# Gated recurrent layer, paged attention layer and squared-ReLU MLPs with layer norms

A Trainium2 kernel in raw Bass, and a series of changes to it. Each change is traced through the code, then its result is given.

The kernel runs 320 prompt and sample tokens through a recurrent layer with matrix state, an attention layer over a paged key-value cache, two MLPs and four layer norms. The sync engine loads weights through the four `raw` buffers; the scalar engine rounds each tile into `WH`, the vector engine puts the remainder into `WL`, and activations are split alike into `XH`/`XL` and `HH`/`HL`. For each of eight chunks a dense tile adds three matmuls into a PSUM bank, which the scalar or vector engine then empties. The engines run separate programs, and only counting semaphores order them: `s_hi` and `s_lo` for splits, `s_mm` for finished tiles, `s_ev` for emptied banks, `s_xh` and `s_xl` for activation chunks. On one engine, `own` makes the engine wait for its own last instruction.

## The inputs

The reference program's inputs, by name, type and shape:

~~~text
x_prompt: float32 [1, 256, 1024]
x_sample: float32 [8, 8, 1024]
state_C: float32 [1, 8, 8, 64, 128]
state_n: float32 [1, 8, 8, 64]
state_m: float32 [1, 8, 8]
cache_k: float32 [80, 128, 8, 128]
cache_v: float32 [80, 128, 8, 128]
page_table: int32 [8, 8]
w_in_a: float32 [1, 1024, 3088]
b_gate_a: float32 [1, 16]
w_out_a: float32 [1, 1024, 1024]
w_q_b: float32 [1, 1024, 1024]
w_out_b: float32 [1, 1024, 1024]
w_kv: float32 [1024, 2048]
w_up: float32 [2, 1024, 4096]
w_down: float32 [2, 4096, 1024]
ln_g: float32 [2, 2, 1024]
ln_b: float32 [2, 2, 1024]
~~~

## The kernel

This version passes the check below. Parts that the changes do not touch are left out, as marked.

~~~python
import numpy as np
import concourse.bass as bass
from concourse import mybir
from contextlib import ExitStack
F32 = mybir.dt.float32
F32R = mybir.dt.float32r
I32 = mybir.dt.int32
ALU = mybir.AluOpType
ACT = mybir.ActivationFunctionType
AX = mybir.AxisListType
DM = 1024
NC8 = DM // 128
TP, TS = 256, 64
T = TP + TS
RING = 12
NB, LS = 8, 8
H = 8
DK = 64
PAGES = 8
PG = 128
NPG = NB * PAGES
BIG = 1.0e30
ALPHA = 4.0 ** 0.25
EPS = 1e-5
QSCALE = 128.0 ** -0.5
Q_QK, Q_V, Q_O, Q_WOA, Q_MLP0, Q_WK, Q_WV, Q_WQ, Q_WOB, Q_MLP1, N_QUADS = 0, 1, 2, 3, 4, 12, 13, 14, 15, 16, 24
SIDE_BY_SIDE = (Q_MLP0, Q_WK, Q_MLP1)
UPS = [Q_MLP0 + 2 * g for g in range(4)] + [Q_MLP1 + 2 * g for g in range(4)]
ACT_QUADS = sorted([Q_QK, Q_V, Q_O, Q_WK, Q_WV, Q_WQ] + UPS)
NT = 8 * N_QUADS
RAW, SPL = 4, 4
SLOPES = [2.0 ** -(h + 1) for h in range(H)]
def constants():
# ... lines 34 to 56 left out
    key = np.tile(np.arange(PAGES * PG) - PAGES * PG, (128, 1)).astype(np.float32)
# ... lines 58 to 64 left out
    n = np.tile(np.arange(4) + 1.0, (128, 2)).astype(np.float32)
# ... lines 66 to 72 left out
def bcast(ap, axis, n):
    v = ap.unsqueeze(axis)
    shape = list(v.shape)
    shape[axis] = n
    return v.to_broadcast(shape)
class Own:
    def __init__(self, eng, sem):
        self.eng, self.sem, self.n, self.shift = eng, sem, 0, 0
    def __call__(self, ins):
        self.n += 1
        ins.then_inc(self.sem, 1)
        self.eng.wait_ge(self.sem, self.shift + self.n)
def evac(t):
    q = t // 8
    mine = q in ACT_QUADS
    before = sum(1 for x in range(q) if (x in ACT_QUADS) == mine)
    return (0 if mine else 1), 8 * before + t % 8 + 1
def build(nc, x_prompt, x_sample, state_C, state_n, state_m, cache_k, cache_v, page_table,
# ... lines 91 to 94 left out
    with ctx:
        at = [nc.sbuf_base + (-nc.sbuf_base) % 64]
        top = nc.sbuf_usable_end
        def put(name, shape, dt=F32, where=at):
            size = 4 * int(np.prod(shape[1:]))
            t = nc.alloc_sbuf_tensor_at(name, shape, dt, offset=where[0])
            where[0] += size + (-size) % 32
            assert where[0] <= top, (name, where[0], top)
            return t
        raw2_at = at[0] + 2 * 8192
        raw = [put(f"raw{i}", [128, 8, 256]) for i in range(RAW)]
        WH = [put(f"w_hi{i}", [128, 8, 128], F32R) for i in range(SPL)]
        WL = [put(f"w_lo{i}", [128, 8, 128], F32R) for i in range(SPL)]
        X = put("x", [128, NC8, T])
        xh_at = at[0]
        XH = put("x_hi", [128, NC8, T], F32R)
        XL = put("x_lo", [128, NC8, T], F32R)
        qk_at = [at[0]]
        hh_at = at[0]
        HH = put("h_hi", [128, NC8, T], F32R)
        HL = put("h_lo", [128, NC8, T], F32R)
        QA = put("q_attn", [128, H, T], F32, qk_at)
        KA = put("k_attn", [128, H, T], F32, qk_at)
        VT = put("v_tok", [128, 3, DM])
        FR = [put(f"fm{i}", [128, T]) for i in range(2)]
        fs_at = at[0]
        FS = [put(f"sq{i}", [128, T]) for i in range(2)]
        A1 = put("sum_x", [128, T])
        A2 = put("sum_xx", [128, T])
        SQ = put("xx", [128, T])
# ... lines 125 to 141 left out
        E = [put(f"decay{i}", [128, 448], F32, a) for i in range(2)]
        W = [put(f"weight{i}", [128, 448], F32, a) for i in range(2)]
        wsK = put("wsk", [128, 3, 512], F32, a)
        wgraw = put("wg_raw", [128, 8, 16], F32, ewk)
        WGH = put("wg_hi", [128, 8, 128], F32R, ewk)
        WGL = put("wg_lo", [128, 8, 128], F32R, ewk)
# ... lines 148 to 159 left out
        CQ = put("state_times_q", [128, 4, 128], F32, cq_at)
# ... lines 161 to 166 left out
        R = [put(f"row{i}", [8, T], F32, a) for i in range(6)]
# ... lines 168 to 176 left out
        KT = [put(f"k_turned{i}", [128, H, 256], F32, b_) for i in range(2)]
        pt_at = [phase]
        PT = [put(f"probs_turned{i}", [128, 16, 128], F32, pt_at) for i in range(2)]
# ... lines 180 to 189 left out
        L = [put(f"logits{i}", [128, 2, PAGES * PG], F32, b_) for i in range(2)]
        PL = [put(f"p_logit{i}", [128, 384], F32, pr) for i in range(2)]
        PTt = [put(f"p_turned{i}", [128, 384], F32, pr) for i in range(2)]
        pst = put("p_stats", [128, 8 * 8], F32, pr)
        ON = []
# ... lines 195 to 198 left out
        KO = [put(f"turned{i}", [128, 3, 128], F32, ko_at) for i in range(2)]
# ... lines 200 to 202 left out
        QZ = [put("q_padded0", [128, H, 4, 32], F32, b_), put("q_padded1", [128, H, 4, 32], F32, free_at)]
        PTo.insert(0, put("own_turned0", [64, 2, 128], F32, b_))
        PO = put("own_probs", [128, 2, 2, 64], F32, b_)
        sm = put("soft_small", [128, 2, 56], F32, b_)
        AT = put("attn_prompt", [128, H, TP], F32, b_)
        AO = put("attn_sample", [128, H, TS], F32, b_)
        ps = [ctx.enter_context(nc.psum_tensor(f"ps{i}", [128, 512], F32)) for i in range(8)]
        def sem(name):
            return ctx.enter_context(nc.semaphore(name))
# ... lines 212 to 254 left out
        SCORE_BANK = (4, 7, 5, 6)
        TURN_BANK = (2, 3, 0, 2)
        def dense_bank(t):
            return ps[9 - t % 8] if t % 8 in (2, 3) and t // 8 in SIDE_BY_SIDE else ps[t % 2]
        def c_bank(j, half):
            return ps[6 - 2 * (j % 2) + half]
        def soft(G):
            return sm[:, G, 0:8], sm[:, G, 8:10], sm[:, G, 10:20]
        def page_banks(P):
            return (2, 3) if P >= 6 and P % 2 else (0, 1)
        block = ctx.enter_context(nc.Block())
        def lhs_k(w):
            return w.rearrange("(k p) n -> p k n", p=128)
        win = w_in_a[0]
        def wsrc(u):
            q, j = u // 4, u % 4
            c = 256 * j
            w, c0 = {Q_QK: (win, 0), Q_V: (win, 1024), Q_O: (win, 2048), Q_WOA: (w_out_a[0], 0),
                     Q_WK: (w_kv, 0), Q_WV: (w_kv, 1024), Q_WQ: (w_q_b[0], 0), Q_WOB: (w_out_b[0], 0)}[q]
            return lhs_k(w[:, c0 + c:c0 + c + 256])
        @block.sync
        def _(sp):
            def load_unit(u, src, more=0):
                if isinstance(more, int) and u < RAW:
                    pass
                else:
                    sp.wait_ge(s_lo, 2 * (u - RAW) + 2 + 2 * more)
                sp.dma_start(raw[u % RAW][:, :, :], src).then_inc(s_raw[u % RAW], 16)
# ... lines 283 to 294 left out
            load_unit(3, wsrc(3))
            sp.dma_start(lnN[0:32, :], ln_g.rearrange("l w (c p) -> (l w c) p", p=128)).then_inc(s_ln, 16)
            sp.dma_start(lnN[32:64, :], ln_b.rearrange("l w (c p) -> (l w c) p", p=128)).then_inc(s_ln, 16)
            sp.dma_start(n0[:, :], state_n[0].rearrange("b h k -> b (h k)")).then_inc(s_n0, 16)
            sp.dma_start(table[:, :], page_table.rearrange("b p -> (b p)").unsqueeze(0)).then_inc(s_tab, 16)
            for j in range(4):
                for h2 in range(2):
                    sp.dma_start(C0[64 * h2:64 * h2 + 64, j, :, :],
                                 state_C[0, :, 2 * j + h2].rearrange("b k v -> k b v")).then_inc(s_c0, 16)
            for u in range(4, 16):
                load_unit(u, wsrc(u))
# ... lines 306 to 313 left out
            for u in range(4 * Q_WK, 4 * Q_WK + 4):
                load_unit(u, wsrc(u))
            sp.wait_ge(s_co, 16 * 8)
            sp.wait_ge(s_po, 16 * 4)
            sp.dma_start(cat[:, :], c_attn).then_inc(s_at, 16)
# ... lines 319 to 355 left out
        def _(pe):
            mm = nc.tensor.matmul
            def dense(t, hi, lo, chunk_ready=None, turn=0, ev_shift=0):
                if t >= 2 and not (t % 8 == 3 and t // 8 in SIDE_BY_SIDE):
                    e, n = evac(t - 2)
                    pe.wait_ge(s_ev[e], n + ev_shift)
                pe.wait_ge(s_lo, t + 1 + 16 * turn)
                out = dense_bank(t)[:, 0:T]
                for k in range(8):
                    if chunk_ready is not None:
                        pe.wait_ge(*chunk_ready(k))
                    mm(out, WH[t % SPL][:, k, :], hi[:, k, :], start=(k == 0), stop=False)
                    mm(out, WH[t % SPL][:, k, :], lo[:, k, :], start=False, stop=False)
                    last = mm(out, WL[t % SPL][:, k, :], hi[:, k, :], start=False, stop=(k == 7))
                last.then_inc(s_mm, 1)
            def dense3(t0, hi, lo, chunks, turn=0, ev_shift=0):
                for i in range(2):
                    e, n = evac(t0 + i - 2)
                    pe.wait_ge(s_ev[e], n + ev_shift)
                for k in range(8):
                    pe.wait_ge(s_xl, chunks + k + 1)
                    for i in range(3):
                        t = t0 + i
                        if k == 0:
                            pe.wait_ge(s_lo, t + 1 + 16 * turn)
                        out = dense_bank(t)[:, 0:T]
                        mm(out, WH[t % SPL][:, k, :], hi[:, k, :], start=(k == 0), stop=False)
# ... lines 383 to 386 left out
            def turn3(bank, src):
                nc.tensor.transpose(bank[:, 0:128], src[:, 0:128], ident)
                nc.tensor.transpose(bank[:, 128:256], src[:, 128:256], ident)
                return nc.tensor.transpose(bank[0:64, 256:384], src[:, 256:320], ident)
            pe.wait_ge(s_base, 16)
            pe.wait_ge(s_x, 32)
            for n in range(8):
                if n >= 2:
                    pe.wait_ge(s_xf, n - 1)
                c = slice(128 * n, 128 * n + 128)
                bank = ps[2 + n % 2]
                nc.tensor.transpose(bank[:, 0:128], VT[:, 0, c], ident)
                nc.tensor.transpose(bank[:, 128:256], VT[:, 1, c], ident)
                nc.tensor.transpose(bank[:, 256:320], VT[0:64, 2, c], ident[0:64, 0:64]).then_inc(s_xt, 1)
            pe.wait_ge(s_ln, 32)
            nc.tensor.transpose(ps[4][:, 0:64], lnN[:, :], ident[0:64, 0:64]).then_inc(s_lnt, 1)
            pe.wait_ge(s_gl, 1)
            for k in range(8):
                pe.wait_ge(s_xl, k + 1)
                mm(ps[5][:, 0:T], WGH[:, k, :], XH[:, k, :], start=(k == 0), stop=False)
                mm(ps[5][:, 0:T], WGH[:, k, :], XL[:, k, :], start=False, stop=False)
                last = mm(ps[5][:, 0:T], WGL[:, k, :], XH[:, k, :], start=False, stop=(k == 7))
            last.then_inc(s_gp, 1)
            for n in range(8):
                dense(8 * Q_QK + n, XH, XL)
            pe.wait_ge(s_n0, 16)
            for j in range(4):
                last = nc.tensor.transpose(ps[7][:, 352 + 8 * j:360 + 8 * j], n0[:, 128 * j:128 * j + 128],
                                           ident[0:8, 0:8])
            pe.wait_ge(s_ws, 1)
            for i in range(3):
                w = 128 if i < 2 else 64
                nc.tensor.transpose(ps[7][0:w, 8 * i:8 * i + 8], R[4][:, 128 * i:128 * i + w], ident[0:8, 0:8])
                nc.tensor.transpose(ps[7][0:w, 24 + 8 * i:32 + 8 * i], R[5][:, 128 * i:128 * i + w], ident[0:8, 0:8])
            pe.wait_ge(s_aex, 2)
            nc.tensor.transpose(ps[7][0:8, 48:56], ael, ident[0:8, 0:8])
            for j in range(4):
                s = sel[:, (8 + j) * 128:(9 + j) * 128]
# ... lines 425 to 427 left out
            def state_times_q():
                pe.wait_ge(s_c0, 16 * 8)
                pe.wait_ge(s_aqz, 1)
                for j in range(4):
                    for bb in range(4):
                        for h2 in range(2):
                            for half in range(2):
                                b, row = 4 * half + bb, 64 * h2 + 32 * half
                                last = mm(ps[2 + 4 * h2][row:row + 32, 128 * j:128 * j + 128],
                                          aqZ[64 * h2:64 * h2 + 64, j, b, :], C0[64 * h2:64 * h2 + 64, j, b, :],
                                          start=(j == 0 and bb == 0), stop=True, skip_group_check=True)
                last.then_inc(s_cq, 1)
            for n in range(8):
                if n == 6:
                    state_times_q()
                dense(8 * Q_V + n, XH, XL)
                if n >= 1:
                    pe.wait_ge(*((s_ev[0]), evac(8 * Q_V + n - 1)[1]))
                    if n >= 3:
                        pe.wait_ge(s_vc, n - 2)
                    turn3(ps[4 + (n - 1) % 2], FR[(n - 1) % 2]).then_inc(s_vt, 1)
            pe.wait_ge(s_ev[0], evac(8 * Q_V + 7)[1])
            pe.wait_ge(s_vc, 6)
            turn3(ps[4 + 7 % 2], FR[7 % 2]).then_inc(s_vt, 1)
            pe.wait_ge(s_ml, 32)
            pe.wait_ge(s_col, 1)
            for h in range(H):
                j, r = h // 2, slice(64 * (h % 2), 64 * (h % 2) + 64)
                hs = sel[:, 128 * h:128 * h + 128]
                S, MB, EM, DEN, NUM = ps[2], ps[3], ps[4], ps[5], ps[6 + h % 2]
# ... lines 458 to 460 left out
                if h >= 1:
                    pe.wait_ge(s_W, h)
                mm(MB[:, 0:T], hs, R[2][:, :], start=True, stop=True)
                mm(S[:, 0:256], kT[r, j, 0:128], qT[r, j, 0:256], start=True, stop=True)
# ... lines 465 to 472 left out
                w = W[h % 2]
                pe.wait_ge(s_W, h + 1)
                c = slice(128 * h, 128 * h + 128)
                def weighted(dst, v0, v1, v2):
                    mm(dst[:, 0:256], v0, w[:, 0:256], start=True, stop=True)
                    mm(dst[:, 128:256], v1, w[:, 256:384], start=False, stop=True, skip_group_check=True)
                    mm(dst[:, 256:320], v2, w[:, 384:448], start=False, stop=True, skip_group_check=True)
# ... lines 480 to 485 left out
                    pe.wait_ge(s_hg, h - 1)
                weighted(NUM, VT[:, 0, c], VT[:, 1, c], VT[:, 2, c])
                mm(NUM[:, 256:320], CQ[r, j, :], ident[r, r], start=False, stop=True, skip_group_check=True)\
                    .then_inc(s_num, 1)
            def state_step(n):
                if n < 2:
                    pe.wait_ge(s_num, H)
                    for i in (2 * n, 2 * n + 1):
                        if i >= 2:
                            pe.wait_ge(s_wk, 2 * i - 2)
                        turn3(ps[2 + i % 2], kT[:, i, :]).then_inc(s_kt, 1)
                if n == 2:
                    pe.wait_ge(s_wk, 8)
                    pe.wait_ge(s_hg, H)
                    for h in range(H):
                        o = ps[3][64 * (h % 2):64 * (h % 2) + 64, 128 * (h // 2):128 * (h // 2) + 128]
                        for q in range(2):
                            mm(o, wsK[:, q, 64 * h:64 * h + 64], VT[:, q, 128 * h:128 * h + 128],
                               start=(q == 0), stop=(q == 1), skip_group_check=True)
                    for q in range(2):
                        mm(ps[4][0:1, :], ones[:, 0:1], wsK[:, q, :], start=(q == 0), stop=(q == 1))
                    mm(ps[5][0:8, :], bmask[0:64, :], wsK[0:64, 2, :], start=True, stop=True).then_inc(s_np, 1)
                if 3 <= n < 7:
                    j = n - 3
                    pe.wait_ge(s_vm, 2 * j + 2)
                    if j == 1:
                        pe.wait_ge(s_nadd, 2)
                    for half in range(2):
                        if j >= 2:
                            pe.wait_ge(s_cadd, 2 * j - 3 + half)
                        rows = slice(32 * half, 32 * half + 32)
                        for c in range(4):
                            h, k0 = 2 * j + c // 2, 128 * j + 32 * c
                            last = mm(c_bank(j, half)[32 * c:32 * c + 32, :], wsK[rows, 2, k0:k0 + 32],
                                      Vm[rows, h, :, :].rearrange("p b v -> p (b v)"), start=True, stop=True,
                                      skip_group_check=True)
                        last.then_inc(s_cp, 1)
            for n in range(8):
                dense(8 * Q_WOA + n, HH, HL, (lambda k: (s_hl, k + 1)) if n == 0 else None)
                state_step(n)
            def ln_stats(l):
                if l == 0:
                    pe.wait_ge(s_nadd, 2)
                q = (Q_WOA, Q_WK - 1, Q_WOB, N_QUADS - 1)[l]
                pe.wait_ge(s_st, l + 1)
                mm(ps[2][:, 0:T], ones, A1[:, :], start=True, stop=False)
                mm(ps[3][:, 0:T], ones, A2[:, :], start=True, stop=False)
                pe.wait_ge(s_ev[1], evac(8 * q + 7)[1])
                mm(ps[2][:, 0:T], ones, X[:, 7, :], start=False, stop=True).then_inc(s_lnp, 1)
                pe.wait_ge(s_sq7, l + 1)
                mm(ps[3][:, 0:T], ones, FS[0][:, :], start=False, stop=True).then_inc(s_lnp, 1)
            def mlp(q0, xl0, hl0):
                up0, dn0 = 8 * q0, 8 * q0 + 8
                def down(g):
                    for n in range(8):
                        dense(dn0 + n, HH, HL, (lambda k: (s_hl, hl0 + k + 1 + 8 * g)) if n == 0 else None, g, 8 * g)
                dense3(up0, XH, XL, xl0)
                for n in range(3, 8):
                    dense(up0 + n, XH, XL)
                down(0)
                with pe.Fori(1, 4) as g:
                    for n in range(8):
                        dense(up0 + n, XH, XL, None, g, 8 * g)
                    down(g)
# ... lines 550 to 552 left out
            def kv_turn(i):
# ... lines 554 to 560 left out
                if i >= 2:
                    pe.wait_ge(*((s_tc, i - 1) if i < 10 else (s_tv, i - 9)))
                turn3(ps[4 + i % 2], src).then_inc(s_tp, 1)
            dense3(8 * Q_WK, XH, XL, 16)
# ... lines 565 to 572 left out
            def p_scores(h):
                if h >= 1:
                    pe.wait_ge(s_pmx, h)
                pe.wait_ge(s_ev[0], evac(8 * Q_WQ + h)[1])
                mm(ps[2][:, 0:128], QA[:, h, 0:128], KA[:, h, 0:128], start=True, stop=True)
                mm(ps[2][:, 128:384], QA[:, h, 128:256], KA[:, h, 0:256], start=True, stop=True).then_inc(s_pS, 1)
            def p_turn(h):
# ... lines 580 to 584 left out
                nc.tensor.transpose(ps[3][:, 128:256], pl[:, 128:256], ident)
                nc.tensor.transpose(ps[3][:, 256:384], pl[:, 256:384], ident).then_inc(s_pT, 1)
            def p_out(h):
                pe.wait_ge(s_pTc, h + 1)
# ... lines 589 to 620 left out
            def own_scores():
# ... lines 622 to 629 left out
                last.then_inc(s_own, 1)
            def score_pair(pair):
                G, bb, r = pair // 16, pair // 4 % 4, pair % 4
                pe.wait_ge(s_kA, 2 * pair + 2)
                pe.wait_ge(s_kD, 2 * pair + 2)
                if pair % 16 == 0:
                    pe.wait_ge(s_qz, G + 1)
# ... lines 637 to 639 left out
                if pair in (16, 18):
                    pe.wait_ge(s_Lr, 2 + pair - 16)
                for a_ in range(2):
                    for j in range(4):
# ... lines 644 to 664 left out
            def o_bank(G, bb):
                return ps[4 + 2 * G + bb // 2]
            def own_values(G):
                pe.wait_ge(s_ptc, 5 * G + 1)
                pe.wait_ge(s_Lr, 6 if G == 0 else 8)
                for bb in range(4):
                    for a_ in range(2):
# ... lines 672 to 710 left out
            for G in range(2):
                probs_turn(G)
                own_values(G)
                for bb in range(4):
                    page_values(G, bb)
                    if G == 1 and bb == 0:
                        out_turn(0)
            out_turn(1)
            for n in range(8):
                dense(8 * Q_WOB + n, XH, XL, (lambda k: (s_xl, 24 + k + 1)) if n == 0 else None)
            ln_stats(2)
            mlp(Q_MLP1, 32, 40)
            ln_stats(3)
            for n in range(8):
                pe.wait_ge(s_t, 15 + n // 2 + 1)
                pe.wait_ge(s_F, n // 2 + 1)
                if n >= 2:
                    pe.wait_ge(s_tc, 8 + n - 1)
                turn3(ps[4 + n % 2], X[:, n, :]).then_inc(s_tp, 1)
        @block.scalar
        def _(act):
            A = nc.scalar.activation
            own = Own(act, s_a)
            def split(t, turn=0):
                u = t // 2
                if t % 2 == 0:
                    act.wait_ge(s_raw[u % RAW], 16 * (u // RAW + 1) + 32 * turn)
                if t >= SPL:
                    act.wait_ge(s_mm, t - SPL + 1 + 16 * turn)
                A(WH[t % SPL][:, :, :], raw[u % RAW][:, :, 128 * (t % 2):128 * (t % 2) + 128], ACT.Copy)\
                    .then_inc(s_hi, 1)
            def tile(t, turn=0):
                act.wait_ge(s_mm, t + 1 + 16 * turn)
                return dense_bank(t)[:, 0:T]
            act.wait_ge(s_gw, 16)
            act.wait_ge(s_gz, 1)
            A(WGH[:, :, 0:8], wgraw[:, :, 0:8], ACT.Copy)
            A(WGH[:, :, 32:40], wgraw[:, :, 8:16], ACT.Copy).then_inc(s_gh, 1)
            for n in range(8):
                act.wait_ge(s_xf, n + 1)
                A(XH[:, n, :], X[:, n, :], ACT.Copy).then_inc(s_xh, 1)
                if n in (3, 5):
                    split((n - 3) // 2)
            split(2)
            split(3)
            def rows_log():
                act.wait_ge(s_gabs, 1)
                own(A(R[2][:, :], R[2][:, :], ACT.Exp, scale=-1.0))
                A(R[2][:, :], R[2][:, :], ACT.Ln, bias=1.0).then_inc(s_gln, 1)
            def rows_exp():
                act.wait_ge(s_mt, 1)
# ... lines 762 to 790 left out
            def h_rounded(h):
                act.wait_ge(s_hg, h + 1)
                A(HH[:, h, :], hg[:, :], ACT.Copy).then_inc(s_hh, 1)
            def abs_den(h):
                act.wait_ge(s_den, h + 1)
                if h >= 2:
                    act.wait_ge(s_hg, h - 1)
                A((A1, A2)[h % 2][:, :], ps[5][:, 0:T], ACT.Abs).then_inc(s_abs, 1)
# ... lines 799 to 822 left out
            def store(dst, src):
                act.dma_start(dst, src, allow_slow_non_contiguous=True).then_inc(s_out, 16)
                outs[0] += 1
            for n in range(8):
                t = 8 * Q_WOA + n
                split(t + 4)
                if n == 3:
                    act.wait_ge(s_np, 1)
                    A(npr[:, :], ps[4][0:1, :], ACT.Copy)
                    A(Wst[:, :], ps[3][:, :], ACT.Copy).then_inc(s_nadd, 1)
                    act.wait_ge(s_nadd, 2)
                    for h2 in range(2):
                        act.dma_start(p_C[0, 0].rearrange("(j t) k v -> t k j v", t=2)[h2],
                                      Wst[64 * h2:64 * h2 + 64, :].rearrange("p (j v) -> p j v", j=4)).then_inc(s_po, 16)
                    act.dma_start(p_n[0, 0].rearrange("h k -> (h k)").unsqueeze(0), npr[:, :]).then_inc(s_po, 16)
                    act.dma_start(s_n[0].rearrange("b h k -> b (h k)"), nout[:, :]).then_inc(s_po, 16)
                if n == 2:
                    act.wait_ge(s_nm, 1)
                    store(p_m[0, 0:1, :].rearrange("a h -> h a"), mnew[:, 0:1])
                    store(s_m[0].rearrange("b h -> h b"), mnew[:, 1:9])
            def ln(l, last=False):
                q = (Q_WOA, Q_WK - 1, Q_WOB, N_QUADS - 1)[l]
                act.wait_ge(s_ev[1], evac(8 * q + 7)[1])
                A(FS[0][:, :], X[:, 7, :], ACT.Square).then_inc(s_sq7, 1)
                act.wait_ge(s_var, l + 1)
                own(A(rs[:, :], var[:, :], ACT.Ln))
                A(rs[:, :], rs[:, :], ACT.Exp, scale=-0.5).then_inc(s_rs, 1)
                if not last:
                    for n in range(2):
                        act.wait_ge(s_t, 5 * l + n + 1)
                        A(XH[:, n, :], X[:, n, :], ACT.Copy).then_inc(s_xh, 1)
                for m in range(0 if last else 1, 4):
                    n = 2 * m + 1
                    act.wait_ge(s_t, 5 * l + m + 2 - last)
                    ins = A(X[:, n, :], X[:, n, :], ACT.Identity, bias=lnT[:, 32 + 8 * l + n:33 + 8 * l + n],
                            scale=lnT[:, 8 * l + n:8 * l + n + 1])
                    if last:
                        ins.then_inc(s_F, 1)
                    else:
                        own(ins)
                        A(XH[:, n - 1:n + 1, :], X[:, n - 1:n + 1, :], ACT.Copy).then_inc(s_xh, 2)
            def mlp(q0):
                with act.Fori(0, 4) as g:
                    mlp_round(8 * q0, q0, g, 8)
            def mlp_last(q0):
                with act.Fori(0, 3) as g:
                    mlp_round(8 * q0, q0, g, 8)
                mlp_round(8 * q0, q0, 3, 4)
            def mlp_round(up0, q0, g, splits):
                sq0 = 8 * UPS.index(q0)
                for n in range(8):
# ... lines 874 to 877 left out
                    A(FR[n % 2][:, :], o, ACT.Relu).then_inc(s_ev[0], 1)
                    split(t + 4, g)
                    act.wait_ge(s_sq, sq0 + n + 1 + 8 * g)
                    A(HH[:, n, :], FS[n % 2][:, :], ACT.Copy).then_inc(s_hh, 1)
                for n in range(splits):
                    split(up0 + 8 + n + 4, g)
            ln(0)
            for j in range(4):
                act.wait_ge(s_cadd, 2 * j + 2)
                for h2 in range(2):
                    act.dma_start(s_C[0, :, 2 * j + h2].rearrange("b k v -> k b v"),
                                  C0[64 * h2:64 * h2 + 64, j, :, :]).then_inc(s_co, 16)
            mlp(Q_MLP0)
            ln(1)
            act.wait_ge(s_po, 16 * 4)
            act.wait_ge(s_out, 16 * outs[0])
            def kv_out(i):
                act.wait_ge(s_tp, i + 1)
# ... lines 896 to 919 left out
            def p_exp(h):
                act.wait_ge(s_pmx, h + 1)
                pl, st = PL[h % 2], pst[:, 8 * h:8 * h + 8]
                A(pl[:, 0:128], pl[:, 0:128], ACT.Exp, bias=st[:, 0:1], accum_out=st[:, 2:3])
                A(pl[:, 128:384], pl[:, 128:384], ACT.Exp, bias=st[:, 1:2], accum_out=st[:, 3:4]).then_inc(s_pex, 1)
            def p_copy(h):
                act.wait_ge(s_pT, h + 1)
                if h >= 2:
                    act.wait_ge(s_pV, h - 1)
                A(PTt[h % 2][:, :], ps[3][:, 0:384], ACT.Copy).then_inc(s_pTc, 1)
# ... lines 930 to 953 left out
            def k_copy(P):
                act.wait_ge(s_used, P + 1)
                if P >= 4:
                    act.wait_ge(s_sc, P // 2 - 1)
                A(KT[P // 2 % 2][:, 0:4, 128 * (P % 2):128 * (P % 2) + 128],
                  ps[page_banks(P)[0]][:, :].rearrange("p (h t) -> p h t", h=4), ACT.Copy).then_inc(s_kA, 1)
# ... lines 960 to 1008 left out
            for n in range(8):
                A(XH[:, n, 0:TP], AT[:, n, :], ACT.Copy).then_inc(s_xhp, 1)
            out_copy(1)
            act.wait_ge(s_ao, 2)
            for n in range(8):
                A(XH[:, n, TP:T], AO[:, n, :], ACT.Copy).then_inc(s_xh, 1)
            for n in range(8):
                split(8 * Q_WOB + n + 4)
# ... lines 1017 to 1034 left out
        def _(dve):
            V = nc.vector
            own = Own(dve, s_d)
            def split(t, turn=0):
                dve.wait_ge(s_hi, t + 1 + 16 * turn)
                V.tensor_tensor(WL[t % SPL][:, :, :], raw[(t // 2) % RAW][:, :, 128 * (t % 2):128 * (t % 2) + 128],
                                WH[t % SPL][:, :, :].bitcast(F32), ALU.subtract).then_inc(s_lo, 1)
            V.memset(VT[64:128, 2, :], 0.0)
            V.memset(WGH[:, :, :].bitcast(F32), 0.0)
            V.memset(WGL[:, :, :].bitcast(F32), 0.0).then_inc(s_gz, 1)
            def x_rest(n):
                dve.wait_ge(s_xf, n + 1)
                dve.wait_ge(s_xh, n + 1)
                V.tensor_tensor(XL[:, n, :], X[:, n, :], XH[:, n, :].bitcast(F32), ALU.subtract).then_inc(s_xl, 1)
            for n in range(8):
                dve.wait_ge(s_xt, n + 1)
                V.tensor_copy(X[:, n, :], ps[2 + n % 2][:, 0:T]).then_inc(s_xf, 1)
                if n >= 1:
                    x_rest(n - 1)
                if n == 3:
                    dve.wait_ge(s_gh, 1)
                    dve.wait_ge(s_gz, 1)
                    V.tensor_tensor(WGL[:, :, 0:8], wgraw[:, :, 0:8], WGH[:, :, 0:8].bitcast(F32), ALU.subtract)
                    V.tensor_tensor(WGL[:, :, 32:40], wgraw[:, :, 8:16], WGH[:, :, 32:40].bitcast(F32),
                                    ALU.subtract).then_inc(s_gl, 1)
            x_rest(7)
            for t in range(3):
                split(t)
            dve.wait_ge(s_lnt, 1)
            V.tensor_copy(lnT[:, :], ps[4][:, 0:64]).then_inc(s_lnc, 1)
            dve.wait_ge(s_gp, 1)
            for w in W:
# ... lines 1067 to 1070 left out
            starts = slice(TP, T, LS)
            V.tensor_scalar(R[0][:, :], ps[5][0:8, 0:T], bg[0:8, 0:1], None, ALU.add)
            own(V.tensor_scalar(R[1][:, :], ps[5][32:40, 0:T], bg[32:40, 0:1], None, ALU.add))
            V.scalar_tensor_tensor(R[2][:, :], R[1][:, :], -1.0, R[1][:, :], ALU.mult, ALU.max).then_inc(s_gabs, 1)
            dve.wait_ge(s_gln, 1)
# ... lines 1076 to 1082 left out
            own(V.tensor_tensor_scan(R[2][:, :], neg, R[0][:, :], 0.0, ALU.add, ALU.max))
            V.tensor_tensor(R[1][:, :], R[3][:, :], R[2][:, :], ALU.add).then_inc(s_mt, 1)
            V.tensor_scalar(R[5][:, 0:TP], R[4][:, 0:TP], R[2][:, TP - 1:TP], None, ALU.subtract)
            V.tensor_tensor(R[5][:, TP:T].rearrange("p (b t) -> p b t", t=LS),
                            R[4][:, TP:T].rearrange("p (b t) -> p b t", t=LS),
                            bcast(R[2][:, ends], 2, LS), ALU.subtract).then_inc(s_wsl, 1)
            V.tensor_tensor(atr[:, :].rearrange("p (b t) -> p b t", t=LS), bcast(m0, 2, LS),
                            R[2][:, TP:T].rearrange("p (b t) -> p b t", t=LS), ALU.subtract).then_inc(s_al, 1)
            V.tensor_tensor(ael, m0, R[2][:, ends], ALU.subtract).then_inc(s_al, 1)
            V.tensor_tensor(mnew[:, 0:1], R[3][:, TP - 1:TP], R[2][:, TP - 1:TP], ALU.add)
            V.tensor_tensor(mnew[:, 1:9], R[3][:, ends], R[2][:, ends], ALU.add).then_inc(s_nm, 1)
            for n in range(8):
                split(8 * Q_QK + n + 3)
# ... lines 1096 to 1110 left out
            def v_copy(n, done, bank):
                c = slice(128 * n, 128 * n + 128)
                V.tensor_copy(VT[:, 0:2, c], bank[:, 0:256].rearrange("p (t c) -> p t c", t=2))
                V.tensor_copy(VT[0:64, 2, c], bank[0:64, 256:384]).then_inc(done, 1)
# ... lines 1115 to 1128 left out
            def weights(h):
                dve.wait_ge(s_E, h + 1)
                if h >= 2:
                    dve.wait_ge(s_num, h - 1)
                w, e = W[h % 2], E[h % 2]
                V.tensor_tensor(w[:, 0:384], ps[2][:, 0:384], e[:, 0:384], ALU.mult)
                V.tensor_tensor(w[0:64, 384:448], ps[2][0:64, 384:448], e[0:64, 384:448], ALU.mult)\
                    .then_inc(s_W, 1)
            def divisor(h):
                d = (A1, A2)[h % 2][:, :]
                dve.wait_ge(s_abs, h + 1)
                dve.wait_ge(s_emc, h + 1)
                own(V.tensor_tensor(d, d, emS[:, :], ALU.max))
                V.scalar_tensor_tensor(d, eo[h % 2][:, :], 1.0, d, ALU.add, ALU.mult).then_inc(s_pd, 1)
            def gated(h):
                dve.wait_ge(s_pd, h + 1)
                own(V.reciprocal(rec[:, :], (A1, A2)[h % 2][:, :]))
                dve.wait_ge(s_num, h + 1)
                if h >= 1:
                    dve.wait_ge(s_hh, h)
                V.tensor_tensor(hg[:, :], ps[6 + h % 2][:, 0:T], rec[:, :], ALU.mult).then_inc(s_hg, 1)
            def h_rest(h):
                dve.wait_ge(s_hh, h + 1)
                V.tensor_tensor(HL[:, h, :], hg[:, :], HH[:, h, :].bitcast(F32), ALU.subtract).then_inc(s_hl, 1)
            for h in range(H):
                decay(h)
# ... lines 1155 to 1173 left out
            def state(n):
# ... lines 1175 to 1185 left out
                if n == 3:
                    dve.wait_ge(s_np, 1)
                    own(V.tensor_tensor(nout[:, :].rearrange("p (h k) -> p h k", h=8),
                                        n0[:, :].rearrange("p (h k) -> p h k", h=8),
                                        bcast(cols[0:8, 48:56], 2, DK), ALU.mult))
                    V.tensor_tensor(nout[:, :], nout[:, :], ps[5][0:8, :], ALU.add).then_inc(s_nadd, 1)
                if n >= 4:
                    j = n - 4
                    for half in range(2):
                        dve.wait_ge(s_cp, 2 * j + half + 1)
                        for bb in range(4):
                            b = 4 * half + bb
                            ins = V.scalar_tensor_tensor(C0[:, j, b, :], C0[:, j, b, :], aeP[:, j, b:b + 1],
                                                         c_bank(j, half)[:, 128 * bb:128 * bb + 128], ALU.mult, ALU.add)
                        ins.then_inc(s_cadd, 1)
            for n in range(8):
                split(8 * Q_WOA + n + 3)
# ... lines 1203 to 1207 left out
            def ln(l, last=False):
                dve.wait_ge(s_lnp, 2 * l + 1)
                if l == 0:
                    dve.wait_ge(s_po, 16 * 4)
                own(V.tensor_scalar(mu[:, :], ps[2][:, 0:T], 1.0 / DM, None, ALU.mult))
                own(V.tensor_tensor(tmp[:, :], mu[:, :], mu[:, :], ALU.mult))
                dve.wait_ge(s_lnp, 2 * l + 2)
                own(V.scalar_tensor_tensor(var[:, :], ps[3][:, 0:T], 1.0 / DM, tmp[:, :], ALU.mult, ALU.subtract))
                V.tensor_scalar(var[:, :], var[:, :], 0.0, EPS, ALU.max, ALU.add).then_inc(s_var, 1)
                for m in range(2):
                    pair = X[:, 2 * m:2 * m + 2, :]
                    own(V.tensor_tensor(pair, pair, bcast(mu[:, :], 1, 2), ALU.subtract))
                dve.wait_ge(s_rs, l + 1)
                own(V.scalar_tensor_tensor(tmp[:, :], rs[:, :], -0.5, var[:, :], ALU.mult, ALU.mult))
                own(V.tensor_tensor(tmp[:, :], tmp[:, :], rs[:, :], ALU.mult))
                own(V.scalar_tensor_tensor(rs[:, :], tmp[:, :], 1.5, rs[:, :], ALU.add, ALU.mult))
                def rest(m):
                    dve.wait_ge(s_xh, (8, 16, 32)[l] + 2 * m + 2)
                    V.tensor_tensor(XL[:, 2 * m:2 * m + 2, :], X[:, 2 * m:2 * m + 2, :],
                                    XH[:, 2 * m:2 * m + 2, :].bitcast(F32), ALU.subtract).then_inc(s_xl, 2)
                def gain(n):
                    return V.tensor_scalar(X[:, n, :], X[:, n, :], lnT[:, 8 * l + n:8 * l + n + 1],
                                           lnT[:, 32 + 8 * l + n:33 + 8 * l + n], ALU.mult, ALU.add)
                if not last:
                    for n in range(2):
                        own(V.tensor_tensor(X[:, n, :], X[:, n, :], rs[:, :], ALU.mult))
                        gain(n).then_inc(s_t, 1)
                    for n in range(2):
                        dve.wait_ge(s_xh, (8, 16, 32)[l] + n + 1)
                        V.tensor_tensor(XL[:, n, :], X[:, n, :], XH[:, n, :].bitcast(F32), ALU.subtract)\
                            .then_inc(s_xl, 1)
                for m in range(0 if last else 1, 4):
                    pair = X[:, 2 * m:2 * m + 2, :]
                    if m >= 2:
                        dve.wait_ge(s_pc, 2 * l + m - 1)
                    own(V.tensor_tensor(pair, pair, bcast(rs[:, :], 1, 2), ALU.mult))
                    gain(2 * m).then_inc(s_t, 1)
                    if m >= 2 and not last:
                        rest(m - 1)
                if not last:
                    rest(3)
            def mlp_round(q0, g, splits):
                c0 = 8 * UPS.index(q0)
                for n in range(8):
                    t = 8 * q0 + n
                    split(t + 3, g)
                    dve.wait_ge(s_ev[0], evac(t)[1] + 8 * g)
                    if n >= 2:
                        dve.wait_ge(s_hh, 8 + c0 + n - 1 + 8 * g)
                    V.tensor_tensor(FS[n % 2][:, :], FR[n % 2][:, :], FR[n % 2][:, :], ALU.mult).then_inc(s_sq, 1)
                    dve.wait_ge(s_hh, 8 + c0 + n + 1 + 8 * g)
                    V.tensor_tensor(HL[:, n, :], FS[n % 2][:, :], HH[:, n, :].bitcast(F32), ALU.subtract)\
                        .then_inc(s_hl, 1)
                dve.wait_ge(s_al2, 8 if q0 == Q_MLP0 else 24)
                for n in range(8):
                    if n < splits:
# ... lines 1264 to 1285 left out
            def p_norm(h):
                dve.wait_ge(s_pex, h + 1)
                pl, st = PL[h % 2], pst[:, 8 * h:8 * h + 8]
                own(V.reciprocal(st[:, 4:6], st[:, 2:4]))
                V.tensor_scalar(pl[:, 0:128], pl[:, 0:128], st[:, 4:5], None, ALU.mult).then_inc(s_pnm, 1)
                V.tensor_scalar(pl[:, 128:384], pl[:, 128:384], st[:, 5:6], None, ALU.mult).then_inc(s_pnm, 1)
            def p_step(i):
                if 0 <= i < H:
                    p_max(i)
                if 0 <= i < H:
                    p_norm(i)
# ... lines 1297 to 1303 left out
            def k_copy(P):
                dve.wait_ge(s_used, P + 1)
                if P >= 4:
                    dve.wait_ge(s_sc, P // 2 - 1)
                V.tensor_copy(KT[P // 2 % 2][:, 4:8, 128 * (P % 2):128 * (P % 2) + 128],
                              ps[page_banks(P)[1]][:, :].rearrange("p (h t) -> p h t", h=4)).then_inc(s_kD, 1)
            def parts(G):
                s = sm[:, G, :]
                return s[:, 22:30], s[:, 30:38], s[:, 38:46], s[:, 46:48], s[:, 48:50], s[:, 50:52], s[:, 52:54]
            def logits(G, c):
# ... lines 1314 to 1317 left out
                V.scalar_tensor_tensor(L[G][:, c // 2, 512 * (c % 2):512 * (c % 2) + 512],
                                       keys[:, 512 * (c % 2):512 * (c % 2) + 512], slope[:, c // 2:c // 2 + 1],
                                       bank[:, :], ALU.mult, ALU.add).then_inc(s_Lr, 1)
            def block_max(G):
                _, mxb, _, omx, _, _, _ = parts(G)
                dve.wait_ge(s_Lr, 4 * G + 4)
                V.tensor_reduce(mxb, L[G][:, :, :].rearrange("p a (n k) -> p (a n) k", n=4), AX.X, ALU.max)
                own(V.tensor_reduce(omx, PO[:, G, :, :], AX.X, ALU.max))
# ... lines 1326 to 1388 left out
            for n in range(8):
                dve.wait_ge(s_xh, 8 * 3 + n + 1)
                V.tensor_tensor(XL[:, n, TP:T], AO[:, n, :], XH[:, n, TP:T].bitcast(F32), ALU.subtract)\
                    .then_inc(s_xl, 1)
            dve.wait_ge(s_al2, 16)
            for n in range(8):
# ... lines 1395 to 1402 left out
        def _(pool):
            G = nc.gpsimd
# ... lines 1405 to 1416 left out
            def centred(l):
                pool.wait_ge(s_var, l + 1)
                for m in range(2, 4):
                    pair = X[:, 2 * m:2 * m + 2, :]
                    G.tensor_tensor(pair, pair, bcast(mu[:, :], 1, 2), ALU.subtract).then_inc(s_pc, 1)
            def scaled(l):
                for m in range(4):
                    pair = X[:, 2 * m:2 * m + 2, :]
                    pool.wait_ge(s_xl, (8, 16, 32)[l] + 2 * m + 2)
                    G.tensor_scalar(pair, pair, ALPHA, 1.0, ALU.mult, ALU.mult).then_inc(s_al2, 2)
            own(G.memset(aqZ[:, :, :, :], 0.0))
            pool.wait_ge(s_bc, 1)
# ... lines 1429 to 1453 left out
INS = ["x_prompt", "x_sample", "state_C", "state_n", "state_m", "cache_k", "cache_v", "page_table", "w_in_a",
       "b_gate_a", "w_out_a", "w_q_b", "w_out_b", "w_kv", "w_up", "w_down", "ln_g", "ln_b"]
OUTS = [(1, TP, DM), (NB, LS, DM), (1, 1, H, DK, 128), (1, 1, H, DK), (1, 1, H), (1, TP, H, 128), (1, TP, H, 128),
        (1, NB, H, DK, 128), (1, NB, H, DK), (1, NB, H), (NB, LS, H, 128), (NB, LS, H, 128)]
def kernel(**inputs):
# ... lines 1459 to 1464 left out
    for name, a in named.items():
        arrays[f"in_{name}_dram"] = a
        args.append(nc.dram_tensor(f"in_{name}_dram", a.shape, mybir.dt.from_np(a.dtype), kind="ExternalInput").ap())
    for i, shape in enumerate(OUTS):
        args.append(nc.dram_tensor(f"out_{i}_dram", shape, F32, kind="ExternalOutput").ap())
# ... lines 1470 to 1473 left out
~~~

## The check

Each version is built for the chip and then run in the instruction-level simulator with its race detector on. The run must end, and the outputs must be finite and agree with the reference within bounds. A version can fail by a data race (a PSUM bank conflict among them), a semaphore race, a deadlock, NaN or inf, wrong values, a read of memory that it has not written, or a refusal by the build. The simulator fills memory that was never written with NaN and refuses most reads of bytes that still belong to an earlier tile.

## Change 1, to the kernel above

~~~diff
--- before.py
+++ after.py
@@ -373,7 +373,8 @@
                     e, n = evac(t0 + i - 2)
                     pe.wait_ge(s_ev[e], n + ev_shift)
                 for k in range(8):
-                    pe.wait_ge(s_xl, chunks + k + 1)
+                    if k % 2 == 0:
+                        pe.wait_ge(s_xl, chunks + k + 2)
                     for i in range(3):
                         t = t0 + i
                         if k == 0:
@@ -722,7 +723,7 @@
             mlp(Q_MLP1, 32, 40)
             ln_stats(3)
             for n in range(8):
-                pe.wait_ge(s_t, 15 + n // 2 + 1)
+                pe.wait_ge(s_t, 12 + n // 2 + 1)
                 pe.wait_ge(s_F, n // 2 + 1)
                 if n >= 2:
                     pe.wait_ge(s_tc, 8 + n - 1)
@@ -749,10 +750,8 @@
             for n in range(8):
                 act.wait_ge(s_xf, n + 1)
                 A(XH[:, n, :], X[:, n, :], ACT.Copy).then_inc(s_xh, 1)
-                if n in (3, 5):
-                    split((n - 3) // 2)
-            split(2)
-            split(3)
+                if n < 4:
+                    split(n)
             def rows_log():
                 act.wait_ge(s_gabs, 1)
                 own(A(R[2][:, :], R[2][:, :], ACT.Exp, scale=-1.0))
@@ -840,6 +839,11 @@
                     act.wait_ge(s_nm, 1)
                     store(p_m[0, 0:1, :].rearrange("a h -> h a"), mnew[:, 0:1])
                     store(s_m[0].rearrange("b h -> h b"), mnew[:, 1:9])
+            for j in range(4):
+                act.wait_ge(s_cadd, 2 * j + 2)
+                for h2 in range(2):
+                    act.dma_start(s_C[0, :, 2 * j + h2].rearrange("b k v -> k b v"),
+                                  C0[64 * h2:64 * h2 + 64, j, :, :]).then_inc(s_co, 16)
             def ln(l, last=False):
                 q = (Q_WOA, Q_WK - 1, Q_WOB, N_QUADS - 1)[l]
                 act.wait_ge(s_ev[1], evac(8 * q + 7)[1])
@@ -847,13 +851,9 @@
                 act.wait_ge(s_var, l + 1)
                 own(A(rs[:, :], var[:, :], ACT.Ln))
                 A(rs[:, :], rs[:, :], ACT.Exp, scale=-0.5).then_inc(s_rs, 1)
-                if not last:
-                    for n in range(2):
-                        act.wait_ge(s_t, 5 * l + n + 1)
-                        A(XH[:, n, :], X[:, n, :], ACT.Copy).then_inc(s_xh, 1)
-                for m in range(0 if last else 1, 4):
+                for m in range(4):
                     n = 2 * m + 1
-                    act.wait_ge(s_t, 5 * l + m + 2 - last)
+                    act.wait_ge(s_t, 4 * l + m + 1)
                     ins = A(X[:, n, :], X[:, n, :], ACT.Identity, bias=lnT[:, 32 + 8 * l + n:33 + 8 * l + n],
                             scale=lnT[:, 8 * l + n:8 * l + n + 1])
                     if last:
@@ -882,11 +882,6 @@
                 for n in range(splits):
                     split(up0 + 8 + n + 4, g)
             ln(0)
-            for j in range(4):
-                act.wait_ge(s_cadd, 2 * j + 2)
-                for h2 in range(2):
-                    act.dma_start(s_C[0, :, 2 * j + h2].rearrange("b k v -> k b v"),
-                                  C0[64 * h2:64 * h2 + 64, j, :, :]).then_inc(s_co, 16)
             mlp(Q_MLP0)
             ln(1)
             act.wait_ge(s_po, 16 * 4)
@@ -1042,22 +1037,18 @@
             V.memset(VT[64:128, 2, :], 0.0)
             V.memset(WGH[:, :, :].bitcast(F32), 0.0)
             V.memset(WGL[:, :, :].bitcast(F32), 0.0).then_inc(s_gz, 1)
-            def x_rest(n):
+            for n in range(8):
+                dve.wait_ge(s_xt, n + 1)
+                V.tensor_copy(X[:, n, :], ps[2 + n % 2][:, 0:T]).then_inc(s_xf, 1)
                 dve.wait_ge(s_xf, n + 1)
                 dve.wait_ge(s_xh, n + 1)
                 V.tensor_tensor(XL[:, n, :], X[:, n, :], XH[:, n, :].bitcast(F32), ALU.subtract).then_inc(s_xl, 1)
-            for n in range(8):
-                dve.wait_ge(s_xt, n + 1)
-                V.tensor_copy(X[:, n, :], ps[2 + n % 2][:, 0:T]).then_inc(s_xf, 1)
-                if n >= 1:
-                    x_rest(n - 1)
                 if n == 3:
                     dve.wait_ge(s_gh, 1)
                     dve.wait_ge(s_gz, 1)
                     V.tensor_tensor(WGL[:, :, 0:8], wgraw[:, :, 0:8], WGH[:, :, 0:8].bitcast(F32), ALU.subtract)
                     V.tensor_tensor(WGL[:, :, 32:40], wgraw[:, :, 8:16], WGH[:, :, 32:40].bitcast(F32),
                                     ALU.subtract).then_inc(s_gl, 1)
-            x_rest(7)
             for t in range(3):
                 split(t)
             dve.wait_ge(s_lnt, 1)
@@ -1225,24 +1216,14 @@
                     dve.wait_ge(s_xh, (8, 16, 32)[l] + 2 * m + 2)
                     V.tensor_tensor(XL[:, 2 * m:2 * m + 2, :], X[:, 2 * m:2 * m + 2, :],
                                     XH[:, 2 * m:2 * m + 2, :].bitcast(F32), ALU.subtract).then_inc(s_xl, 2)
-                def gain(n):
-                    return V.tensor_scalar(X[:, n, :], X[:, n, :], lnT[:, 8 * l + n:8 * l + n + 1],
-                                           lnT[:, 32 + 8 * l + n:33 + 8 * l + n], ALU.mult, ALU.add)
-                if not last:
-                    for n in range(2):
-                        own(V.tensor_tensor(X[:, n, :], X[:, n, :], rs[:, :], ALU.mult))
-                        gain(n).then_inc(s_t, 1)
-                    for n in range(2):
-                        dve.wait_ge(s_xh, (8, 16, 32)[l] + n + 1)
-                        V.tensor_tensor(XL[:, n, :], X[:, n, :], XH[:, n, :].bitcast(F32), ALU.subtract)\
-                            .then_inc(s_xl, 1)
-                for m in range(0 if last else 1, 4):
-                    pair = X[:, 2 * m:2 * m + 2, :]
+                for m in range(4):
+                    n, pair = 2 * m, X[:, 2 * m:2 * m + 2, :]
                     if m >= 2:
                         dve.wait_ge(s_pc, 2 * l + m - 1)
                     own(V.tensor_tensor(pair, pair, bcast(rs[:, :], 1, 2), ALU.mult))
-                    gain(2 * m).then_inc(s_t, 1)
-                    if m >= 2 and not last:
+                    V.tensor_scalar(X[:, n, :], X[:, n, :], lnT[:, 8 * l + n:8 * l + n + 1],
+                                    lnT[:, 32 + 8 * l + n:33 + 8 * l + n], ALU.mult, ALU.add).then_inc(s_t, 1)
+                    if m >= 1 and not last:
                         rest(m - 1)
                 if not last:
                     rest(3)
~~~

The change gives all four chunk pairs of `ln` one path with four `s_t` increments a layer, waits on `s_xl` by pairs in `dense3`, reorders the first splits and `XL` subtractions, and moves the `s_C` stores ahead of `ln(0)`. Two things are to be checked: whether every `s_t` wait matches four increments a layer, and whether `s_cadd` can reach 8 without scalar-engine work placed after those stores.

In the new `ln` the vector engine runs `for m in range(4)` in every layer, and each turn has one `.then_inc(s_t, 1)`, so four layers end at 16. The scalar engine waits for `4 * l + m + 1`, supplied by the increment on chunk `2 * m`; the scaling of the pair by `rs` has passed `own` by then, so chunk `2 * m + 1` is ready. The tensor engine's `12 + n // 2 + 1` runs from 13 to 16, all in layer 3. Every wait matches. In `dense3` the wait at an even `k` covers chunk `k + 1` as well, and `split(0)` to `split(3)` wait only for `s_raw`.

`s_cadd` gains two in each of `state(4)` to `state(7)`, whose `n >= 4` branch waits only for `s_cp`, up to 8. The scalar engine reaches the stores after `split(35)`, which waits for `s_mm` at 32, dense tile 31. `state_step(6)`, the last to post `s_cp`, precedes that tile, and the Trainium skill's TensorE page has matmuls complete in program order, so `s_cp` is 8. The vector engine's `split(34)` needs `s_hi` at 35; 36 are posted. The scalar engine's next post, `s_sq7`, serves `ln_stats`. The stores' waits are met.

Verdict: it passes the check.

Result: the version passed the check.

## Change 2, on top of change 1

~~~diff
--- before.py
+++ after.py
@@ -373,8 +373,7 @@
                     e, n = evac(t0 + i - 2)
                     pe.wait_ge(s_ev[e], n + ev_shift)
                 for k in range(8):
-                    if k % 2 == 0:
-                        pe.wait_ge(s_xl, chunks + k + 2)
+                    pe.wait_ge(s_xl, chunks + k + 1)
                     for i in range(3):
                         t = t0 + i
                         if k == 0:
@@ -399,8 +398,6 @@
                 nc.tensor.transpose(bank[:, 0:128], VT[:, 0, c], ident)
                 nc.tensor.transpose(bank[:, 128:256], VT[:, 1, c], ident)
                 nc.tensor.transpose(bank[:, 256:320], VT[0:64, 2, c], ident[0:64, 0:64]).then_inc(s_xt, 1)
-            pe.wait_ge(s_ln, 32)
-            nc.tensor.transpose(ps[4][:, 0:64], lnN[:, :], ident[0:64, 0:64]).then_inc(s_lnt, 1)
             pe.wait_ge(s_gl, 1)
             for k in range(8):
                 pe.wait_ge(s_xl, k + 1)
@@ -414,6 +411,8 @@
             for j in range(4):
                 last = nc.tensor.transpose(ps[7][:, 352 + 8 * j:360 + 8 * j], n0[:, 128 * j:128 * j + 128],
                                            ident[0:8, 0:8])
+            pe.wait_ge(s_ln, 32)
+            nc.tensor.transpose(ps[4][:, 0:64], lnN[:, :], ident[0:64, 0:64]).then_inc(s_lnt, 1)
             pe.wait_ge(s_ws, 1)
             for i in range(3):
                 w = 128 if i < 2 else 64
~~~

The change makes `dense3` wait on `s_xl` once per chunk again and moves the `lnN` transpose into `ps[4]` from before the gate matmuls to after the `Q_QK` dense tiles. Two things are to be checked: whether `s_xl` covers each chunk `k` that `dense3` reads, and whether the tensor engine reaches the transpose using only `s_lo` increments that the vector engine posts before its wait on `s_lnt`.

`rest(m)` adds 2 to `s_xl` when both chunks of pair `m` are written. With `chunks + k + 1`, `k` of 0 and 1 are both released by the first pair's 2, and `k` of 6 and 7 by the last pair's 8. Every chunk that `dense3` reads is covered.

After its chunk loop the vector engine runs `for t in range(3):` with `split(t)`, which brings `s_lo` to 3, and then stands at `dve.wait_ge(s_lnt, 1)`. The fourth increment belongs to `split(8 * Q_QK + n + 3)` with `n` of 0, which lies behind that wait in a strict FIFO queue. `s_lnt` is posted by the `lnN` transpose, now behind eight `Q_QK` calls of `dense`. Tile 3 among them needs `s_lo` at 4.

So the transpose needs tile 3, tile 3 needs `split(3)`, and `split(3)` needs the transpose. The rest follows: `rows_log` waits for `s_gabs`, posted after the `s_lnt` wait, so the scalar engine stops too. In the lines left out it empties tile 0 only after that, so the tensor engine already stands at tile 2, whose wait needs `s_ev[0]` at 1; with that wait met, it would stand at tile 3. The sync engine's `load_unit` for unit 5 needs `s_lo` at 4. The program cannot end.

Verdict: it deadlocks.

Result: the version deadlocked.

~~~text
DeadlockException: Deadlock detected!
simulate(): machine quiescent with 22 timeline(s) still parked — deadlock:
  core 0 I-10272: parked on SemWait { wait: SyncWait { sync_type: semaphore, id: 143, ant_name: Some("pairs_used"), wait_mode: sem_ge_imm, wait_value: Some(1), wait_reg: None }, receive_overhead_ns: 35 }
  core 0 I-10273: parked on DeviceAcquire { device: Engine { engine: Pool, component: WAIT_STAGE }, role: OTHER, parts: DeviceParts { mask: 65535, mode: 0 } }
  core 0 I-10274: parked on DeviceAcquire { device: Engine { engine: Pool, component: WAIT_STAGE }, role: OTHER, parts: DeviceParts { mask: 65535, mode: 0 } }
  core 0 I-10275: parked on DeviceAcquire { device: Engine { engine: Pool, component: WAIT_STAGE }, role: OTHER, parts: DeviceParts { mask: 65535, mode: 0 } }
[cut]
~~~

## Change 3, on top of change 1

~~~diff
--- before.py
+++ after.py
@@ -723,7 +723,7 @@
             mlp(Q_MLP1, 32, 40)
             ln_stats(3)
             for n in range(8):
-                pe.wait_ge(s_t, 12 + n // 2 + 1)
+                pe.wait_ge(s_t, 15 + n // 2 + 1)
                 pe.wait_ge(s_F, n // 2 + 1)
                 if n >= 2:
                     pe.wait_ge(s_tc, 8 + n - 1)
~~~

The change raises the base of the tensor engine's `s_t` wait in the final `turn3` loop from 12 to 15, leaving the `s_F` wait beside it as it was. Two things are to be checked: whether both halves of each `X` pair are final before `turn3` reads them, and whether the `s_t` increments of the four `ln` calls reach `15 + n // 2 + 1` for every `n`.

In `ln` with `last` set, chunk `2 * m` of a pair is written by the vector engine's `V.tensor_scalar`, which adds 1 to `s_t`, and chunk `2 * m + 1` by the scalar engine's `ACT.Identity` instruction, which adds 1 to `s_F`. The loop waits for `s_F` at `n // 2 + 1`, and a wait of 16 or more on `s_t` lies at or past the last pair's increment. Whatever `turn3` reads is therefore final.

In the version it starts from, the vector engine's loop in `ln` is `for m in range(4)` for every layer, with one `s_t` increment a turn. Four calls give 4 * 4 = 16 and no more. The new wait asks for 16 at `n` of 0 and 1, for 17 at 2 and 3, then 18 and 19.

The first two turns go through. At `n` of 2 the tensor engine stands at the `s_t` wait, ahead of its `s_F` and `s_tc` waits. With layer 3 finished, all sixteen increments are spent, so the wait is never met. The remaining six `turn3` calls and their `s_tp` increments are never issued: a deadlock.

Verdict: it deadlocks.

Result: the version deadlocked.

~~~text
DeadlockException: Deadlock detected!
simulate(): machine quiescent with 5 timeline(s) still parked — deadlock:
  The program has branches, so an instruction said to be still to come may never run.
  Core 0: PE is stuck at I-7409 (EventSemaphore, just before kernel.py:389): centred (Sem177) is 16 and must be >= 17. Everything found on this core that adds to it has run; DVE I-10254 (TensorScalarPtr, kernel.py:1224) is the last in program order.
  Core 0: ACT is stuck at I-8719 (EventSemaphore, just before kernel.py:1020): turn_done (Sem180) is 18 and must be >= 19. PE I-7412 (Matmult, kernel.py:391) would add 1, but comes 3 instructions after I-7409, where PE is stuck; 5 more instructions would add to it.
[cut]
~~~

## Change 4, to the kernel above

~~~diff
--- before.py
+++ after.py
@@ -1057,7 +1057,6 @@
                     V.tensor_tensor(WGL[:, :, 0:8], wgraw[:, :, 0:8], WGH[:, :, 0:8].bitcast(F32), ALU.subtract)
                     V.tensor_tensor(WGL[:, :, 32:40], wgraw[:, :, 8:16], WGH[:, :, 32:40].bitcast(F32),
                                     ALU.subtract).then_inc(s_gl, 1)
-            x_rest(7)
             for t in range(3):
                 split(t)
             dve.wait_ge(s_lnt, 1)
~~~

The change removes the call `x_rest(7)` that follows the vector engine's loop over the eight chunks of `X`, leaving the calls inside the loop, which are made with `n - 1`. Two things are to be checked: whether `XL[:, 7, :]` is written before the gate and `Q_QK` matmuls read it, and whether `s_xl` reaches each count that the tensor engine waits for.

Inside the loop, `x_rest(n - 1)` runs for `n` of 1 to 7, so it covers chunks 0 to 6; the removed call was the one that wrote `XL[:, 7, :]`. The gate matmuls read that chunk at `k` of 7, in `mm(ps[5][:, 0:T], WGH[:, k, :], XL[:, k, :], start=False, stop=False)`, and the `Q_QK` tiles read it later. It is unwritten at both, but `pe.wait_ge(s_xl, k + 1)` stands before the first read, so the tensor engine comes to that wait before it reads the missing data.

Each `x_rest` adds 1 to `s_xl`, so the loop leaves it at 7. The tensor engine passes `k` of 0 to 6 and stands at `k` of 7, which needs 8.

The vector engine goes on through three calls of `split` and its `s_lnt` wait, whose transpose was issued before the gate loop, and then stands at `dve.wait_ge(s_gp, 1)`. `s_gp` is posted by the last gate matmul, at `k` of 7. The next increments of `s_xl` are in `ln`, behind that wait. The tensor engine waits for the vector engine's eighth `s_xl`, and the vector engine for the tensor engine's `s_gp`: a deadlock.

Verdict: it deadlocks.

Result: the version deadlocked.

~~~text
DeadlockException: Deadlock detected!
simulate(): machine quiescent with 56 timeline(s) still parked — deadlock:
  core 0 I-10284: parked on SemWait { wait: SyncWait { sync_type: semaphore, id: 143, ant_name: Some("pairs_used"), wait_mode: sem_ge_imm, wait_value: Some(1), wait_reg: None }, receive_overhead_ns: 35 }
  core 0 I-10285: parked on DeviceAcquire { device: Engine { engine: Pool, component: WAIT_STAGE }, role: OTHER, parts: DeviceParts { mask: 65535, mode: 0 } }
  core 0 I-10286: parked on DeviceAcquire { device: Engine { engine: Pool, component: WAIT_STAGE }, role: OTHER, parts: DeviceParts { mask: 65535, mode: 0 } }
  core 0 I-10287: parked on DeviceAcquire { device: Engine { engine: Pool, component: WAIT_STAGE }, role: OTHER, parts: DeviceParts { mask: 65535, mode: 0 } }
[cut]
~~~
